# A change to a kernel

A Trainium2 kernel in raw Bass. Each change is traced through the code before it is run; then its result is given, and at the end why.

## The inputs

From the reference program:

~~~python
D_MODEL = 1024
BATCH = 1
SEQ = 256
DEPTH = 2
N_MEM = 256
EPS = 1e-6
NEG_INF = -1e30
MOBA_HEADS = 8
MOBA_HEAD_DIM = 64
MOBA_WIDTH = MOBA_HEADS * MOBA_HEAD_DIM
MOBA_BLOCK = 256
MOBA_TOPK = 3
MOBA_Q_CHUNK = 32
ROPE_THETA = 10000.0
SSM_WIDTH = 512
SSM_GROUP = 16
SSM_GROUPS = SSM_WIDTH // SSM_GROUP
SSM_STATE = 64
DT_MIN = 1e-3
DT_MAX = 1e-1
GDN_HEADS = 4
GDN_HEAD_DIM = 128
GDN_WIDTH = GDN_HEADS * GDN_HEAD_DIM
GDN_CONV = 4
GDN_CHUNK = 64
XA_HEADS = 4
XA_HEAD_DIM = 128
XA_WIDTH = XA_HEADS * XA_HEAD_DIM
D_FF = 2816
N_EXPERTS = 8
TOP_K = 2
N_DENSE = (DEPTH + 1) // 2
N_MOE = DEPTH // 2
N_BRANCH = 3
IN_SIZES = (MOBA_WIDTH, MOBA_WIDTH, MOBA_WIDTH,
            SSM_WIDTH,
            GDN_WIDTH, GDN_WIDTH, GDN_WIDTH,
            GDN_HEADS, GDN_HEADS,
            GDN_WIDTH,
            D_MODEL, D_MODEL, D_MODEL)
D_IN = 3 * MOBA_WIDTH + SSM_WIDTH + 4 * GDN_WIDTH + 2 * GDN_HEADS + N_BRANCH * D_MODEL
~~~

The reference program's inputs, by name, type and shape:

~~~text
x: float32 [1, 256, 1024]
mem: float32 [1, 256, 1024]
positions: int32 [1, 256]
norm_mix: float32 [2, 1024]
w_in: float32 [2, 1024, 7176]
ssm_a_re: float32 [2, 32, 64]
ssm_a_im: float32 [2, 32, 64]
ssm_log_dt: float32 [2, 32]
ssm_b_re: float32 [2, 32, 64, 16]
ssm_b_im: float32 [2, 32, 64, 16]
ssm_c_re: float32 [2, 32, 16, 64]
ssm_c_im: float32 [2, 32, 16, 64]
ssm_d: float32 [2, 512]
ssm_w_glu: float32 [2, 512, 2048]
gdn_conv: float32 [2, 4, 1536]
gdn_a_log: float32 [2, 4]
gdn_dt_bias: float32 [2, 4]
gdn_norm: float32 [2, 128]
w_up_moba: float32 [2, 512, 1024]
w_up_gdn: float32 [2, 512, 1024]
w_out: float32 [2, 1024, 1024]
norm_xa: float32 [2, 1024]
norm_mem: float32 [2, 1024]
xa_wq: float32 [2, 1024, 512]
xa_wk: float32 [2, 1024, 512]
xa_wv: float32 [2, 1024, 512]
xa_wo: float32 [2, 512, 1024]
norm_ffn: float32 [2, 1024]
ffn_w_gate: float32 [1, 1024, 2816]
ffn_w_up: float32 [1, 1024, 2816]
ffn_w_down: float32 [1, 2816, 1024]
moe_w_router: float32 [1, 1024, 8]
moe_w_gate: float32 [1, 8, 1024, 2816]
moe_w_up: float32 [1, 8, 1024, 2816]
moe_w_down: float32 [1, 8, 2816, 1024]
norm_final: float32 [1024]
~~~

## The kernel

This version passes the check below. Parts that the changes do not touch are left out, as marked.

~~~python
import math
from contextlib import ExitStack
import concourse.bass as bass
from concourse import mybir
def hybrid_trunk(nc: bass.Bass, x_d, mem_d, positions_d, norm_mix_d, w_in_d, a_re_d, a_im_d, log_dt_d,
                 b_re_d, b_im_d, c_re_d, c_im_d, ssm_d_d, w_glu_d, conv_d, a_log_d, dt_bias_d,
                 gdn_norm_d, w_up_moba_d, w_up_gdn_d, w_out_d, norm_xa_d, norm_mem_d, wq_d, wk_d, wv_d,
                 wo_d, norm_ffn_d, ffn_gate_d, ffn_up_d, ffn_down_d, router_d, moe_gate_d, moe_up_d,
                 moe_down_d, norm_final_d, out_d):
    F32 = mybir.dt.float32
    I32 = mybir.dt.int32
    ALU = mybir.AluOpType
    ACT = mybir.ActivationFunctionType
    AX = mybir.AxisListType
    P = 128
    SEQ, D = x_d.shape[1], x_d.shape[2]
    DEPTH = w_in_d.shape[0]
    NT = SEQ // P
    KD = D // P
    W = w_up_moba_d.shape[1]
    KW = W // P
    EPS = 1e-6
# ... lines 23 to 29 stand in the diff
    D_FF = ffn_gate_d.shape[2]
    FC = 256
# ... lines 32 to 68 left out
    U_GLU, U_UPM, U_WK, U_WV, U_UPG, U_OUT, U_WQ, U_WO = 14, 16, 17, 18, 19, 20, 22, 23
# ... lines 70 to 91 left out
    with ctx:
        def sb(name, shape, dt=F32):
            return ctx.enter_context(nc.sbuf_tensor(name, shape, dt))
# ... lines 95 to 98 left out
        def sem(name):
            return ctx.enter_context(nc.semaphore(name))
# ... lines 101 to 103 left out
            def take(self, *shape):
                n = int(math.prod(shape))
                v = self.buf[:, self.at:self.at + n]
                self.at += n
                assert self.at <= self.end, (self.at, self.end)
                if len(shape) > 1:
                    names = "abcd"[:len(shape)]
                    v = v.rearrange(f"p ({' '.join(names)}) -> p {' '.join(names)}",
                                    **{n_: s for n_, s in zip(names, shape)})
                return v
# ... lines 114 to 121 left out
        v_tok = sb("v_tok", [P, NT, W])
# ... lines 123 to 139 left out
        ident = sb("ident", [P, P])
        ones = sb("ones", [P, P])
# ... lines 142 to 148 stand in the diff
        steps = sb("steps", [P, SEQ])
        before = sb("before", [P, P])
# ... lines 151 to 153 left out
        gnorm_bc = sb("gnorm_bc", [P, DEPTH, GD])
# ... lines 155 to 164 left out
        st = sb("st", [P, 112])
# ... lines 166 to 175 left out
        ss, rstd = st[:, 0:2], st[:, 2:4]
        mx, nm, rs = st[:, 4:8], st[:, 8:12], st[:, 12:16]
# ... lines 178 to 184 stand in the diff
        half_rstd, sq_rstd, x_scale, x_neg = (st[:, 96 + 2 * i:98 + 2 * i] for i in range(4))
        row_rstd = s5c[:, 4:12, :].rearrange("p a n -> p (a n)")
# ... lines 187 to 204 left out
        mqT, mkT = rm.take(KW, SEQ), rm.take(KW, SEQ)
        m_oT = rm.take(KW, SEQ)
# ... lines 207 to 209 left out
        glu_y = [rm.take(512) for _ in range(2)]
# ... lines 211 to 239 stand in the diff
        memnT = hT[:, :, :]
# ... lines 241 to 246 left out
        x_mx, x_nm, x_rs = (st[:, 16 + i * XH * NT:16 + (i + 1) * XH * NT] for i in range(3))
# ... lines 248 to 342 left out
        B = [ctx.enter_context(nc.psum_tensor(f"bank{i}", [P, 512], F32)) for i in range(8)]
# ... lines 344 to 370 left out
        up_ps, up_used = sem("up_ps"), sem("up_used")
# ... lines 372 to 386 stand in the diff
        mg_ready, mg_ps, wo_ps, wo_used = sem("mg_ready"), sem("mg_ps"), sem("wo_ps"), sem("wo_used")
# ... lines 388 to 613 left out
        def _(pool):
            chain = [0]
            def link(ins):
                chain[0] += 1
                ins.then_inc(pool_chain, 1)
                pool.wait_ge(pool_chain, chain[0])
            def keep(v, pattern, base, cm):
                link(nc.gpsimd.affine_select(out=v, in_=v, pattern=pattern, base=base, channel_multiplier=cm,
                                             compare_op=ALU.is_ge, fill=0.0))
# ... lines 623 to 640 left out
            nc.gpsimd.memset(st[:, :], 0.0).then_inc(consts, 1)
            with nc.allow_non_contiguous_dma("one position per partition"):
                pool.dma_start(pos_i[:, :], positions_d[0].rearrange("(t p) -> p t", p=P)).then_inc(tables_in, 16)
            for l in range(DEPTH):
                pool.dma_start(small_bc[:, l, 0, :], a_log_d[l:l + 1, :].to_broadcast([P, GH])).then_inc(tables_in, 16)
                pool.dma_start(small_bc[:, l, 1, :], dt_bias_d[l:l + 1, :].to_broadcast([P, GH])).then_inc(tables_in, 16)
                pool.dma_start(gnorm_bc[:, l, :], gdn_norm_d[l:l + 1, :].to_broadcast([P, GD])).then_inc(tables_in, 16)
# ... lines 648 to 650 left out
            nc.gpsimd.tensor_copy(rows[96:128, 1, :].rearrange("p (g s) -> p g s", g=2),
                                  dtr[96:128, :].unsqueeze(2).to_broadcast([32, 2, 64])).then_inc(consts, 1)
# ... lines 653 to 661 stand in the diff
            link(nc.gpsimd.memset(wide, 0.0))
            for k in range(6):
# ... lines 664 to 666 left out
                keep(q, [[-2 * b, P // (2 * b)], [0, b]], -b, 1)
# ... lines 668 to 674 stand in the diff
                                               pattern=[[-1, P]], base=0, channel_multiplier=1,
                                               compare_op=ALU.is_ge, fill=NEG)
# ... lines 677 to 692 left out
            for l in range(DEPTH):
# ... lines 694 to 710 left out
                pool.wait_ge(glu_ps, 4 * (l + 1))
# ... lines 712 to 723 stand in the diff
                    for e in range(1, NE):
# ... lines 725 to 750 left out
        def _(act):
            chain = [0]
            def link(ins):
                chain[0] += 1
                ins.then_inc(act_chain, 1)
                act.wait_ge(act_chain, chain[0])
# ... lines 757 to 782 left out
            def evac_norm(n, dst, gain, at, done, banks=range(4)):
                for b in banks:
                    act.wait_ge(norm_ps, 4 * n + b + 1)
                    for i in range(2):
# ... lines 787 to 789 left out
                        else:
                            last = nc.scalar.activation(dst[:, k, :], B[4 + b][:, i * SEQ:(i + 1) * SEQ], ACT.Copy,
                                                        scale=gain[:, at + k:at + k + 1])
# ... lines 793 to 876 left out
            for l in range(DEPTH):
# ... lines 878 to 912 left out
                def late_out(n_):
                    for t in range(NT):
# ... lines 915 to 924 left out
                        nc.scalar.activation(gates[:, t, g * 512:(g + 1) * 512], src, ACT.Tanh,
                                             scale=half_rstd[:, t:t + 1]).then_inc(fill_evac, 1)
# ... lines 927 to 944 left out
                def moba_exp(h):
# ... lines 946 to 951 left out
                    nc.scalar.activation(p[:, P:3 * P], p[:, P:3 * P], ACT.Exp, bias=nm[:, o + 1:o + 2],
                                         scale=MD ** -0.5, accum_out=rs[:, o + 1:o + 2]).then_inc(ms_exp, 1)
# ... lines 954 to 987 left out
                def first_taps(js):
                    for j in js:
                        nc.scalar.activation(cv[:, j, :], raw[:, j, 0:SEQ], ACT.Copy,
                                             scale=p_conv[:, 48 * l + j:48 * l + j + 1]).then_inc(cv_tap, 1)
                def conv_tanh(i):
                    act.wait_ge(cv_pre, 3 * l + i + 1)
                    nc.scalar.activation(silu_tmp[i], cv[:, 4 * i:4 * i + 4, :].rearrange("p c n -> p (c n)"), ACT.Tanh,
                                         scale=0.5).then_inc(cv_th, 1)
# ... lines 996 to 999 left out
                for k in range(KD):
                    nc.scalar.activation(memnT[:, k, :], memT[:, k, :], ACT.Copy,
                                         scale=gain_mem[:, l * KD + k:l * KD + k + 1]).then_inc(memn_ready, 1)
                act.wait_ge(g_z, l + 1)
                nc.scalar.activation(ealog, small_bc[:, l, 0, :], ACT.Exp)
                link(nc.scalar.activation(gate_e, gate_e, ACT.Exp, scale=-1.0))
                nc.scalar.activation(gate_e, gate_e, ACT.Ln, bias=eps_col[:, 2:3]).then_inc(g_ln, 1)
                nc.scalar.activation(beta.rearrange("p (t h) -> p t h", t=NT),
                                     ab.rearrange("p (t c h) -> p t c h", t=NT, c=2)[:, :, 1, :],
                                     ACT.Tanh, scale=0.5).then_inc(gate_tanh, 1)
# ... lines 1010 to 1012 left out
                for i in range(4):
                    act.wait_ge(cv_ready, 3 * l + i // 2 + 1)
# ... lines 1015 to 1018 left out
                for i in range(4):
                    act.wait_ge(cv_ss, 4 * l + i + 1)
                    r_ = rq[i]
                    last = nc.scalar.activation(r_, B[4 + i][:, :], ACT.Ln, bias=eps_col[:, 1:2])
                link(last)
# ... lines 1024 to 1044 stand in the diff
                                     scale=0.5).then_inc(gate_tanh, 1)
                for k in range(6):
                    for t in range(NT) if k > 0 else ():
                        n = (6 * l + k) * NT + t
                        act.wait_ge(w_ps, n + 1)
                        nc.scalar.activation(W_lvl[:, t], B[t][:, 0:GH * GL].rearrange("p (h n) -> p h n", h=GH),
                                             ACT.Copy).then_inc(w_evac, 1)
                    if k == 0:
# ... lines 1053 to 1078 stand in the diff
                        unit_split_hi(l, U_OUT, [0])
                    act.wait_ge(og_ps, NT * l + t + 1)
# ... lines 1081 to 1090 left out
                if l % 2 == 1:
                    act.dma_start(gain_bc, norm_ffn_d[l:l + 1, :].to_broadcast([P, D])).then_inc(gain_in, 16)
# ... lines 1093 to 1126 left out
                if l == DEPTH - 1:
                    act.dma_start(gain_out, norm_final_d.rearrange("(a n) -> a n", a=1).to_broadcast([P, D])).then_inc(gain_in, 16)
# ... lines 1129 to 1136 left out
                if l % 2 == 0:
                    for b in range(4):
                        act.wait_ge(norm_ps, 4 * n + b + 1)
                        for i in range(2):
                            k = 2 * b + i
                            last = nc.scalar.activation(fx[:, HI, k, :], B[4 + b][:, i * SEQ:(i + 1) * SEQ], ACT.Copy,
                                                        scale=gain_ffn[:, l * KD + k:l * KD + k + 1])
# ... lines 1144 to 1263 left out
        def _(dve):
            V = nc.vector
            chain = [0]
            def link(ins):
                chain[0] += 1
                ins.then_inc(dve_chain, 1)
                dve.wait_ge(dve_chain, chain[0])
# ... lines 1271 to 1280 left out
            def unit_split_lo(l, j, groups):
                for i in groups:
                    m = FIRST_SPLIT[j] + i
                    dve.wait_ge(split_hi, unit_splits(l) + m + 1)
                    V.tensor_tensor(unit_lo(j, i), unit_raw(j, i), unit_hi(l, m).bitcast(F32), ALU.subtract).then_inc(split_lo, 1)
# ... lines 1286 to 1338 left out
            for l in range(DEPTH):
# ... lines 1340 to 1550 left out
                V.scalar_tensor_tensor(gate_e, gate_z, -1.0, gate_z, ALU.mult, ALU.max).then_inc(g_z, 1)
# ... lines 1552 to 1571 left out
                def decay_steps():
                    dve.wait_ge(g_ln, l + 1)
# ... lines 1574 to 1577 left out
                    last.then_inc(g_step, 1)
                    dve.wait_ge(gate_tanh, 2 * l + 1)
                    V.tensor_scalar(beta, beta, 0.5, 0.5, ALU.mult, ALU.add)
                def silu(i):
                    dve.wait_ge(cv_th, 3 * l + i + 1)
                    c4 = cv[:, 4 * i:4 * i + 4, :].rearrange("p c n -> p (c n)")
                    V.scalar_tensor_tensor(c4, silu_tmp[i], 1.0, c4, ALU.add, ALU.mult).then_inc(cv_ready, 1)
                for i in range(4):
                    if i > 0:
                        taps(i, range(8))
                    if i == 3:
                        silu(0)
# ... lines 1590 to 1592 left out
                silu(1)
                dve.wait_ge(gc_ps, l + 1)
                V.tensor_copy(gcum, B[3][:, 0:NT * GH]).then_inc(gc_sb, 1)
# ... lines 1596 to 1602 stand in the diff
                for w in range(1, 4):
# ... lines 1604 to 1667 stand in the diff
                            ps = B[t][:, 0:GH * GL].rearrange("p (h n) -> p h n", h=GH)
# ... lines 1669 to 1687 stand in the diff
                    dve.wait_ge(og_rs, NT * l + t + 1)
                    for h in range(GH):
                        j = t * GH + h
# ... lines 1691 to 1712 stand in the diff
                    V.tensor_tensor(g_r[LO][:, :, at], B[4 + t][:, :].rearrange("p (k n) -> p k n", n=P),
                                    g_r[HI][:, :, at].bitcast(F32), ALU.subtract).then_inc(x_lo, 1)
                normed(0)
                square_sums(1)
# ... lines 1717 to 1719 left out
                unit_split_lo(l, U_OUT, range(2))
# ... lines 1721 to 1732 left out
                for b in range(4):
                    dve.wait_ge(x_hi, xs_base(l) + X_MG + b + 1)
                    V.tensor_tensor(merged_r[LO][:, 2 * b:2 * b + 2, :], B[4 + b][:, :].rearrange("p (c n) -> p c n", n=SEQ),
                                    merged_r[HI][:, 2 * b:2 * b + 2, :].bitcast(F32), ALU.subtract).then_inc(x_lo, 1)
# ... lines 1737 to 2023 left out
        def _(pe):
# ... lines 2025 to 2089 left out
            for l in range(DEPTH):
# ... lines 2091 to 2311 left out
                def memory_values(t, ks):
                    w = slot(U_WV)[:, 0:4096].rearrange("p (k w) -> p k w", w=512)
                    for k in ks:
                        last = mm(B[2 + t][:, :], memnT[:, k, t * P:(t + 1) * P], w[:, k, :],
                                  start=k == 0, stop=k == KD - 1)
                    if k == KD - 1:
                        last.then_inc(xk_ps, 1)
                pe.wait_ge(ms_exp, MH * (l + 1))
                pe.wait_ge(g_step, l + 1)
                mm(B[3][:, 0:NT * GH], cum_mask[:, :], gstep, start=True, stop=True).then_inc(gc_ps, 1)
# ... lines 2322 to 2328 left out
                for t in range(NT):
                    pe.wait_ge(g_diag, NT * l + t + 1)
                    mm(B[t][:, :], ones[:, :], gdiag[:, t].rearrange("p h n -> p (h n)"), start=True,
                       stop=True).then_inc(row_ps, 1)
                pe.wait_ge(gc_sb, l + 1)
                memory_keys(1, 3)
                pe.wait_ge(cv_rs, 4 * (l + 1))
# ... lines 2336 to 2368 stand in the diff
                        else:
                            pe.wait_ge(xz_ready, n - NT + 1)
                        for h, b, r_ in blocks:
                            last = mm(B[t][r_, h * GL:(h + 1) * GL], M_lvl[k][r_, t, h, :], XZ[r_, t, 1, h, :],
# ... lines 2373 to 2426 stand in the diff
                    for h in range(GH):
                        last = tr(B[4 + t][:, h * P:(h + 1) * P], o_tok[:, t, h, :], ident[:, :])
                    last.then_inc(og_ps, 1)
                    if t == 0:
                        memory_values(1, [6])
                    if t == 1:
                        up(U_UPG, g_r, 8 * l + 4, None, [1], UP_ORDER)
# ... lines 2434 to 2708 left out
~~~

## The check

Each version is built for the chip and then run in the instruction-level simulator with its race detector on. The run must end, and the outputs must be finite and agree with the reference within bounds. A version can fail by a data race, a semaphore race, a deadlock, NaN or inf, wrong values, a read of memory that it has not written, or a refusal by the build. The simulator fills memory that was never written with NaN and refuses most reads of bytes that still belong to an earlier tile.

## Change 1, to the kernel above

~~~diff
--- before.py
+++ after.py
@@ -23,7 +23,6 @@
     NEG = -1e30
     MH, MD = 8, 64
     GH, GD, GL = 4, 128, 64
-    NCHUNK = SEQ // GL
     XH, XD = 4, 128
     NS5 = 16
     NQ = 4
@@ -142,7 +141,7 @@
         cum_mask = sb("cum_mask", [P, P])
         level_mask = sb("level_mask", [P, 6, GL])
         ident2 = sb("ident2", [P, GL])
-        causal2 = sb("causal2", [P, GL])
+        later_neg = sb("later_neg", [P, P])
         causal = sb("causal", [P, 3 * P])
         pad_at = next_at()
         b_pad = sb("b_pad", [P, 2, NS5, 2, 16])
@@ -178,7 +177,7 @@
         ab = st[:, 16:32]
         gate_z, gate_e = st[:, 32:40], st[:, 40:48]
         gcum, beta = st[:, 48:56], st[:, 56:64]
-        bexp = st[:, 64:72]
+        gsuf = st[:, 64:68]
         gstep = st[:, 80:88]
         ealog = st[:, 88:92]
         mem_ss, mem_rstd = st[:, 92:94], st[:, 94:96]
@@ -211,29 +210,32 @@
         gl_tmp = [rm.take(512) for _ in range(2)]
         rg = Region(phase, PH)
         cv = rg.take(12, SEQ)
-        k_tok = rg.take(NT, GH, GD)
-        kbeg = rg.take(NT, GH, GD)
-        vbeta = rg.take(NT, GH, GD)
-        kdec = rg.take(NT, GH, GD)
-        e_row = rg.take(NT, GH, P)
-        dec_buf, decT_buf, qkT_buf = rg.take(NT, GH, P), rg.take(NT, GH, P), rg.take(NT, GH, P)
+        o_tok = rg.take(NT, GH, GD)
+        k_rs = rg.take(NT, GH, GD)
+        v_s = rg.take(NT, GH, GD)
+        off_buf = rg.take(NT, GH, GD)
+        D4 = rg.take(4, GH, P)
+        decT = rg.take(4, GH, P)
         def compact(v):
             return v.rearrange("p (t h n) -> p t h n", t=NT, h=GH)
         def flat(v):
             return v.rearrange("p t h n -> p (t h n)")
         HB = NT * GH * GL
-        dec, decT, qkT = (compact(flat(v)[:, 0:HB]) for v in (dec_buf, decT_buf, qkT_buf))
-        vn = rg.take(GH, GD)
-        wT = dec_buf
-        o_tok, g_oT = k_tok, kbeg.rearrange("p t h d -> p (t h d)").rearrange("p (k n) -> p k n", k=KW)
+        vn0 = rg.take(GH, GD)
+        v1r, vn1 = (v_tok[:, t, :].rearrange("p (h n) -> p h n", h=GH) for t in range(NT))
+        A10T = decT[:, 3]
+        Zf = D4[:, 0:NT]
+        A21 = flat(off_buf)[:, HB:2 * HB].rearrange("p (t h n) -> p t h n", t=NT, h=GH)
+        TT, T10, T11 = 0, 1, 2
+        DIAG = (TT, T11)
         XZ = uT[:, :, :].rearrange("p q n -> p (q n)").rearrange("p (t a h n) -> p t a h n", t=NT, a=2, h=GH)
-        state = v_tok[:, :, :].rearrange("p t (h n) -> p t h n", h=GH)
-        rq = [flat(v)[:, j * 512:(j + 1) * 512] for v in (kbeg, vbeta) for j in range(2)]
+        rq = [flat(v)[:, j * 512:(j + 1) * 512] for v in (k_rs, v_s) for j in range(2)]
         halves = [spare_half(i // 2, i % 2) for i in range(6)]
-        A_low, W_lvl, DTm, Dcl = (compact(halves[i][:, j * HB:(j + 1) * HB]) for i in (0, 3) for j in range(2))
+        A_low, W_lvl = (compact(halves[0][:, j * HB:(j + 1) * HB]) for j in range(2))
+        dec = compact(halves[3][:, 0:HB])
         M_lvl = [compact(halves[(1, 2, 4)[k // 2]][:, (k % 2) * HB:(k % 2 + 1) * HB]) for k in range(6)]
         gdiag = compact(halves[5])
-        silu_tmp = [halves[i] for i in (3, 5, 2)]
+        silu_tmp = [halves[3], halves[5], flat(o_tok)]
         square_tmp = [halves[i][:, j * 512:(j + 1) * 512] for i in (4, 0) for j in range(2)]
         rx = Region(phase, PH)
         xnT = rx.take(KD, SEQ)
@@ -372,15 +374,15 @@
         glu_ps, glu_th, glu_used = sem("glu_ps"), sem("glu_th"), sem("glu_used")
         cv_tap, cv_pre, cv_th, cv_ready, cv_sq, cv_ss, cv_rs, kq_ready = (
             sem(n) for n in ("cv_tap", "cv_pre", "cv_th", "cv_ready", "cv_sq", "cv_ss", "cv_rs", "kq_ready"))
-        g_z, gate_tanh, g_ln, g_step, gc_ps, gc_sb, g_bexp, g_diag, row_ps = (
-            sem(n) for n in ("g_z", "gate_tanh", "g_ln", "g_step", "gc_ps", "gc_sb", "g_bexp", "g_diag", "row_ps"))
-        dec_in, dec_ready, kv_ps, kv_evac, kk_ps, a_ready, qk_ready = (
-            sem(n) for n in ("dec_in", "dec_ready", "kv_ps", "kv_evac", "kk_ps", "a_ready", "qk_ready"))
+        g_z, gate_tanh, g_ln, g_step, gc_ps, gc_sb, g_diag, row_ps = (
+            sem(n) for n in ("g_z", "gate_tanh", "g_ln", "g_step", "gc_ps", "gc_sb", "g_diag", "row_ps"))
+        dec_in, dec_ready, vt_ps, vt_evac, kk_ps, a_ready, qk_ps, qk_ready = (
+            sem(n) for n in ("dec_in", "dec_ready", "vt_ps", "vt_evac", "kk_ps", "a_ready", "qk_ps", "qk_ready"))
         xz_init, m_ready, w_ps, w_evac, xz_ps, xz_ready = (
             sem(n) for n in ("xz_init", "m_ready", "w_ps", "w_evac", "xz_ps", "xz_ready"))
-        uw_in, uw_ps, w_done, qd_ready = (sem(n) for n in ("uw_in", "uw_ps", "w_done", "qd_ready"))
-        vn_ps, vn_ready, o_ps, su_ps, s_ready, o_evac = (
-            sem(n) for n in ("vn_ps", "vn_ready", "o_ps", "su_ps", "s_ready", "o_evac"))
+        v6_ps, w6_evac, z6_ps, zf_ready = (sem(n) for n in ("v6_ps", "w6_evac", "z6_ps", "zf_ready"))
+        vn_ps, vn_ready, r_ps, v1_ready, o_ps, o_evac = (
+            sem(n) for n in ("vn_ps", "vn_ready", "r_ps", "v1_ready", "o_ps", "o_evac"))
         diag_ready, row_rstd_ps = sem("diag_ready"), sem("row_rstd_ps")
         og_ss, og_rs, og_ready, og_ps = sem("og_ss"), sem("og_rs"), sem("og_ready"), sem("og_ps")
         x_hi, x_lo = sem("x_hi"), sem("x_lo")
@@ -653,9 +655,6 @@
             pool.wait_ge(consts, 3)
             link(nc.gpsimd.memset(cum_mask[:, :], 1.0))
             keep(cum_mask[:, :], [[1, P]], 0, -1)
-            cm2 = cum_mask[:, :].rearrange("p (a b) -> p a b", b=GL)
-            keep(cm2, [[-GL, P // GL], [0, GL]], 0, 1)
-            keep(cm2, [[GL, P // GL], [0, GL]], GL - 1, -1)
             link(nc.gpsimd.memset(before[:, :], 1.0))
             keep(before[:, :], [[1, P]], -1, -1)
             wide = phase[:, 8192:8192 + 6 * P].rearrange("p (k n) -> p k n", n=P)
@@ -668,7 +667,7 @@
                 keep(q, [[2 * b, P // (2 * b)], [0, b]], 2 * b - 1, -1)
             link(nc.gpsimd.tensor_tensor(level_mask[:, :, :], wide[:, :, 0:GL], wide[:, :, GL:P], ALU.add))
             link(nc.gpsimd.tensor_tensor(ident2[:, :], ident[:, 0:GL], ident[:, GL:P], ALU.add))
-            link(nc.gpsimd.tensor_tensor(causal2[:, :], cum_mask[:, 0:GL], cum_mask[:, GL:P], ALU.add))
+            link(nc.gpsimd.tensor_scalar(later_neg[:, :], cum_mask[:, :], -NEG, NEG, ALU.mult, ALU.add))
             link(nc.gpsimd.memset(causal[:, :], 0.0))
             for at in (0, 2 * P):
                 last = nc.gpsimd.affine_select(out=causal[:, at:at + P], in_=causal[:, at:at + P],
@@ -712,12 +711,17 @@
                 for t in range(NT):
                     nc.gpsimd.tensor_copy(XZ[:, t].rearrange("p a h n -> p (a h) n"),
                                           ident2[:, :].unsqueeze(1).to_broadcast([P, 2 * GH, GL])).then_inc(xz_init, 1)
-                pool.wait_ge(a_ready, l + 1)
+                pool.wait_ge(a_ready, 2 * l + 1)
                 for k in range(6):
                     for t in range(NT):
                         nc.gpsimd.tensor_tensor(M_lvl[k][:, t], A_low[:, t],
                                                 level_mask[:, k, :].unsqueeze(1).to_broadcast([P, GH, GL]),
                                                 ALU.mult).then_inc(m_ready, 1)
+                pool.wait_ge(m_ready, 6 * NT * (l + 1))
+                pool.wait_ge(dec_ready, 3 * (l + 1))
+                for t in range(NT):
+                    nc.gpsimd.memset(Zf[GL:P, t, :, 0:GL], 0.0).then_inc(xz_init, 1)
+                pool.wait_ge(xz_init, 2 * NT * (l + 1))
                 if l == 0:
                     pool.wait_ge(wo_ps, 4)
                     link(nc.gpsimd.memset(h_e, 0.0))
@@ -1024,21 +1028,16 @@
                 for i in (2, 3, 0, 1):
                     r_ = rq[i]
                     nc.scalar.activation(r_, r_, ACT.Exp, scale=-0.5).then_inc(cv_rs, 1)
-                act.wait_ge(gc_sb, l + 1)
-                nc.scalar.activation(bexp, gcum, ACT.Exp).then_inc(g_bexp, 1)
-                act.wait_ge(dec_in, NT * (l + 1))
-                for t in range(NT):
-                    nc.scalar.activation(dec[:, t], Dcl[:, t], ACT.Exp, scale=-1.0).then_inc(dec_ready, 1)
-                for t in range(NT):
-                    nc.scalar.activation(e_row[:, t], B[t][:, :].rearrange("p (h n) -> p h n", h=GH),
-                                         ACT.Exp).then_inc(dec_ready, 1)
-                    nc.scalar.activation(decT[:, t], DTm[:, t], ACT.Exp).then_inc(dec_ready, 1)
+                act.wait_ge(dec_in, 3 * l + 1)
+                nc.scalar.activation(dec[:, :], dec[:, :], ACT.Exp, scale=-1.0).then_inc(dec_ready, 1)
                 conv_tanh(2)
-                for t in range(NT):
-                    act.wait_ge(kv_ps, 4 * l + t + 1)
-                    nc.scalar.activation(k_tok[:, t], B[4 + t][:, :].rearrange("p (h n) -> p h n", h=GH),
-                                         ACT.Copy).then_inc(kv_evac, 1)
+                act.wait_ge(dec_in, 3 * l + 2)
+                nc.scalar.activation(A21[GL:P], A21[GL:P], ACT.Exp, scale=-1.0).then_inc(dec_ready, 1)
                 keys_copy(1)
+                def values_turned(t):
+                    act.wait_ge(vt_ps, NT * l + t + 1)
+                    nc.scalar.activation(v_s[:, t], B[3 if t == 0 else 7][:, :].rearrange("p (h n) -> p h n", h=GH),
+                                         ACT.Copy, scale=0.5).then_inc(vt_evac, 1)
                 act.wait_ge(row_ps, NT * (l + 1))
                 nc.scalar.activation(gdiag.rearrange("p t h n -> p (t h n)"),
                                      z_tok[:, :, :].rearrange("p t n -> p (t n)"), ACT.Tanh,
@@ -1053,26 +1052,32 @@
                         act.wait_ge(w_ps, (6 * l + 1) * NT)
                     if k in (0, 2, 4):
                         unit_split_hi(l, U_UPG, [k // 2])
+                    if k in (0, 2):
+                        values_turned(k // 2)
+                    if k == 1:
+                        act.wait_ge(dec_in, 3 * (l + 1))
+                        nc.scalar.activation(decT[:, 0:3], D4[:, 0:3], ACT.Exp).then_inc(dec_ready, 1)
+                for t in range(NT):
+                    act.wait_ge(v6_ps, NT * l + t + 1)
+                    nc.scalar.activation(W_lvl[0:GL, t], B[t][0:GL, 0:GH * GL].rearrange("p (h n) -> p h n", h=GH),
+                                         ACT.Copy).then_inc(w6_evac, 1)
                 unit_split_hi(l, U_UPG, [3])
-                for t in range(NT):
-                    act.wait_ge(uw_ps, NT * l + t + 1)
-                    for b in range(2):
-                        last = nc.scalar.activation(wT[:, t, :, b * GL:(b + 1) * GL],
-                                                    B[6 * t + b][:, 0:GH * GL].rearrange("p (h n) -> p h n", h=GH),
-                                                    ACT.Copy, scale=-1.0)
-                    last.then_inc(w_done, 1)
                 def norm_factor(t):
                     act.wait_ge(og_ss, NT * l + t + 1)
                     z_t = gate_z[:, t * GH:(t + 1) * GH]
                     link(nc.scalar.activation(z_t, z_t, ACT.Ln, scale=1.0 / GD, bias=eps_col[:, 0:1]))
                     nc.scalar.activation(z_t, z_t, ACT.Exp, scale=-0.5).then_inc(og_rs, 1)
-                for c in range(NCHUNK):
-                    rows_ = slice((c % 2) * GL, (c % 2 + 1) * GL)
-                    act.wait_ge(o_ps, NCHUNK * l + c + 1)
-                    nc.scalar.activation(o_tok[rows_, c // 2], B[5 + c % 2][rows_, :].rearrange("p (h n) -> p h n", h=GH),
+                def out_copy(t):
+                    act.wait_ge(o_ps, NT * l + t + 1)
+                    nc.scalar.activation(o_tok[:, t], B[7 - t][:, :].rearrange("p (h n) -> p h n", h=GH),
                                          ACT.Copy).then_inc(o_evac, 1)
-                    if c == 2:
-                        norm_factor(0)
+                act.wait_ge(vn_ps, NT * l + 1)
+                nc.scalar.activation(vn0, B[0][:, :].rearrange("p (h n) -> p h n", h=GH), ACT.Copy).then_inc(vn_ready, 1)
+                out_copy(0)
+                act.wait_ge(vn_ps, NT * l + 2)
+                nc.scalar.activation(vn1, B[0][:, :].rearrange("p (h n) -> p h n", h=GH), ACT.Copy).then_inc(vn_ready, 1)
+                norm_factor(0)
+                out_copy(1)
                 for t in range(NT):
                     if t == 1:
                         norm_factor(1)
@@ -1596,7 +1601,8 @@
                 dve.wait_ge(gc_sb, l + 1)
                 gc3 = gcum.rearrange("p (t h) -> p t h", t=NT)
                 be3 = beta.rearrange("p (t h) -> p t h", t=NT)
-                bx3 = bexp.rearrange("p (t h) -> p t h", t=NT)
+                def per_token(s3, t):
+                    return s3[:, t, :].unsqueeze(2).to_broadcast([P, GH, P])
                 for t in range(NT):
                     V.tensor_tensor(gdiag[:, t], ident[:, :].unsqueeze(1).to_broadcast([P, GH, P]),
                                     gc3[:, t, :].unsqueeze(2).to_broadcast([P, GH, P]), ALU.mult).then_inc(g_diag, 1)
@@ -1604,64 +1610,76 @@
                     taps(w, range(8, 12))
                 for t in range(NT):
                     dve.wait_ge(row_ps, NT * l + t + 1)
+                    row = B[t][:, :].rearrange("p (h n) -> p h n", h=GH)
+                    if t == 0:
+                        link(V.tensor_tensor(gsuf, gc3[:, 0, :], row[:, :, P - 1], ALU.subtract))
+                    else:
+                        V.tensor_tensor(D4[:, T10], row, gsuf.unsqueeze(2).to_broadcast([P, GH, P]), ALU.subtract)
+                    last = V.tensor_tensor(D4[:, DIAG[t]], row, per_token(gc3, t), ALU.subtract)
+                link(last)
+                for t in range(NT):
                     for b in range(2):
                         r_ = slice(b * GL, (b + 1) * GL)
-                        last = V.tensor_tensor(DTm[r_, t], B[t][r_, :].rearrange("p (h n) -> p h n", h=GH)[:, :, r_],
-                                               gc3[r_, t, :].unsqueeze(2).to_broadcast([GL, GH, GL]), ALU.subtract)
-                    link(last)
-                    link(V.tensor_scalar(Dcl[:, t], DTm[:, t], 0.0, None, ALU.max))
-                    V.tensor_scalar(DTm[:, t], DTm[:, t], 0.0, None, ALU.min).then_inc(dec_in, 1)
+                        last = V.tensor_scalar(dec[r_, t], D4[r_, DIAG[t], :, r_], 0.0, None, ALU.max)
+                last.then_inc(dec_in, 1)
+                for t in range(NT):
+                    last = V.tensor_scalar(A21[GL:P, t], D4[GL:P, DIAG[t], :, 0:GL], 0.0, None, ALU.max)
+                last.then_inc(dec_in, 1)
                 for n, i in enumerate((2, 3, 0, 1)):
                     dve.wait_ge(cv_rs, 4 * l + n + 1)
                     r_ = rq[i]
                     c2 = cv[:, 2 * i:2 * i + 2, :].rearrange("p c n -> p (c n)")
                     V.scalar_tensor_tensor(c2, r_, GD ** -0.5 if i < 2 else 1.0, c2, ALU.mult, ALU.mult).then_inc(kq_ready, 1)
-                silu(2)
-                def per_token(s3, t):
-                    return s3[:, t, :].unsqueeze(2).to_broadcast([P, GH, GD])
                 def heads(v):
                     return v.rearrange("p t h n -> p (t h) n")
                 be2 = beta.unsqueeze(2).to_broadcast([P, NT * GH, GL])
-                dve.wait_ge(g_bexp, l + 1)
-                link(V.tensor_tensor(bexp, bexp, beta, ALU.mult))
                 dve.wait_ge(kk_ps, 2 * l + 1)
-                dve.wait_ge(dec_ready, 3 * NT * l + NT)
+                dve.wait_ge(dec_ready, 3 * l + 1)
                 link(V.tensor_tensor(heads(A_low), B[6][:, :].rearrange("p (h n) -> p h n", n=GL), heads(dec), ALU.mult))
                 V.tensor_tensor(heads(A_low), heads(A_low), be2, ALU.mult).then_inc(a_ready, 1)
-                for t in range(NT):
-                    dve.wait_ge(kv_ps, 4 * l + 2 + t + 1)
-                    V.scalar_tensor_tensor(vbeta[:, t], B[4 + t][:, :].rearrange("p (h n) -> p h n", h=GH), 0.5,
-                                           per_token(be3, t), ALU.mult, ALU.mult).then_inc(uw_in, 1)
+                silu(2)
                 gz = gdiag.rearrange("p t h n -> p (t h) n")
+                def qk_decayed(i):
+                    dve.wait_ge(qk_ps, 4 * l + i + 2)
+                    if i == 0:
+                        dve.wait_ge(dec_ready, 3 * (l + 1))
+                        V.tensor_tensor(decT[:, T11], B[3][:, :].rearrange("p (h n) -> p h n", h=GH), decT[:, T11],
+                                        ALU.mult).then_inc(qk_ready, 1)
+                    else:
+                        v = decT[:, TT:T10 + 1, 2 * i - 2:2 * i, :].rearrange("p a h n -> p h a n")
+                        V.tensor_tensor(v, B[5 + i][:, :].rearrange("p (h a n) -> p h a n", h=2, a=2), v,
+                                        ALU.mult).then_inc(qk_ready, 1)
                 def beside_level(k):
                     if k == 0:
-                        dve.wait_ge(dec_ready, 3 * NT * (l + 1))
-                        link(V.tensor_tensor(heads(decT), heads(decT), causal2[:, :].unsqueeze(1).to_broadcast([P, NT * GH, GL]),
-                                             ALU.mult))
-                        dve.wait_ge(kk_ps, 2 * l + 2)
-                        V.tensor_tensor(heads(qkT), B[7][:, :].rearrange("p (h n) -> p h n", n=GL), heads(decT),
+                        dve.wait_ge(kk_ps, 2 * (l + 1))
+                        dve.wait_ge(dec_ready, 3 * l + 2)
+                        a21 = heads(A21)[GL:P]
+                        link(V.tensor_tensor(a21, B[7][GL:P, :].rearrange("p (h n) -> p h n", n=GL), a21, ALU.mult))
+                        V.tensor_tensor(a21, a21, be2[GL:P], ALU.mult).then_inc(a_ready, 1)
+                        for t in range(NT):
+                            d = D4[:, DIAG[t]]
+                            last = V.scalar_tensor_tensor(d, d, 0.0, later_neg[:, :].unsqueeze(1).to_broadcast([P, GH, P]),
+                                                          ALU.min, ALU.add)
+                        last.then_inc(dec_in, 1)
+                    if k == 2:
+                        dve.wait_ge(dec_ready, 3 * (l + 1))
+                        dve.wait_ge(qk_ps, 4 * l + 1)
+                        V.tensor_tensor(A10T, B[6][:, :].rearrange("p (h n) -> p h n", h=GH), decT[:, T10],
                                         ALU.mult).then_inc(qk_ready, 1)
+                        dve.wait_ge(qk_ready, 4 * l + 1)
+                    if k >= 3:
+                        qk_decayed(k - 3)
                     if k == 1:
-                        for t in range(NT):
-                            dve.wait_ge(kv_evac, NT * l + t + 1)
-                            V.tensor_tensor(kbeg[:, t], k_tok[:, t], per_token(bx3, t), ALU.mult)
-                            V.tensor_tensor(kdec[:, t], k_tok[:, t],
-                                            decT[:, t, :, GL - 1].unsqueeze(2).to_broadcast([P, GH, GD]), ALU.mult)
-                    if k == 2:
-                        for t in range(NT):
-                            qc = cv[:, 0:4, t * P:(t + 1) * P]
-                            V.tensor_tensor(qc, qc, e_row[:, t], ALU.mult).then_inc(qd_ready, 1)
-                    if k == 3:
                         dve.wait_ge(gate_tanh, 2 * l + 2)
                         V.scalar_tensor_tensor(gz, gz, 1.0, z_tok[:, :, :].rearrange("p t (h n) -> p (t h) n", h=GH),
                                                ALU.add, ALU.mult)
-                    if k == 4:
+                    if k == 2:
                         V.scalar_tensor_tensor(gz, gz, 0.5, gnorm_bc[:, l, :].unsqueeze(1).to_broadcast([P, NT * GH, GD]),
                                                ALU.mult, ALU.mult)
                 for k in range(6):
                     for t in range(NT):
                         if k == 0:
-                            dve.wait_ge(xz_init, NT * l + t + 1)
+                            dve.wait_ge(xz_init, 2 * NT * l + t + 1)
                             dve.wait_ge(m_ready, 6 * NT * l + t + 1)
                             V.tensor_tensor(XZ[:, t, 0], XZ[:, t, 0], M_lvl[0][:, t], ALU.subtract)
                             dve.wait_ge(w_ps, 6 * NT * l + t + 1)
@@ -1669,19 +1687,34 @@
                             V.tensor_tensor(XZ[:, t, 1], XZ[:, t, 1], ps, ALU.subtract).then_inc(xz_ready, 1)
                             continue
                         dve.wait_ge(xz_ps, (5 * l + k - 1) * NT + t + 1)
-                        a0 = 0 if k < 5 else 1
-                        v = XZ[:, t, a0:2].rearrange("p a h n -> p (a h n)")
-                        V.tensor_tensor(v, v, B[4 + t][:, a0 * GH * GL:2 * GH * GL], ALU.subtract).then_inc(xz_ready, 1)
-                    if k in (1, 3, 5):
+                        v = XZ[:, t].rearrange("p a h n -> p (a h n)")
+                        V.tensor_tensor(v, v, B[4 + t][:, :], ALU.subtract).then_inc(xz_ready, 1)
+                    if k in (1, 3):
                         unit_split_lo(l, U_UPG, [k // 2])
                     for t in range(NT):
                         dve.wait_ge(xz_ready, (6 * l + k) * NT + t + 1)
-                    beside_level(k)
-                unit_split_lo(l, U_UPG, [3])
-                sq_buf = vbeta.rearrange("p t h n -> p (t h) n")
+                    if k < 5:
+                        beside_level(k)
+                def by_beta(t, r_):
+                    return be3[r_, t, :].unsqueeze(2).to_broadcast([GL, GH, GL])
+                for t in range(NT):
+                    for b in range(2):
+                        r_ = slice(b * GL, (b + 1) * GL)
+                        V.tensor_tensor(Zf[r_, t, :, r_], XZ[r_, t, 1], by_beta(t, r_), ALU.mult)
+                for t in range(NT):
+                    dve.wait_ge(z6_ps, NT * l + t + 1)
+                    V.scalar_tensor_tensor(Zf[0:GL, t, :, GL:P], B[4 + t][0:GL, 0:GH * GL].rearrange("p (h n) -> p h n", h=GH),
+                                           -1.0, by_beta(t, slice(0, GL)), ALU.mult, ALU.mult).then_inc(zf_ready, 1)
+                beside_level(5)
+                dve.wait_ge(r_ps, l + 1)
+                dve.wait_ge(vt_evac, NT * (l + 1))
+                V.tensor_tensor(v1r, v_s[:, 1], B[1][:, :].rearrange("p (h n) -> p h n", h=GH),
+                                ALU.subtract).then_inc(v1_ready, 1)
+                unit_split_lo(l, U_UPG, [2])
+                sq_buf = v_s.rearrange("p t h n -> p (t h) n")
                 def square_sums(t):
                     hs = slice(t * GH, (t + 1) * GH)
-                    dve.wait_ge(o_evac, NCHUNK * l + 2 * t + 2)
+                    dve.wait_ge(o_evac, NT * l + t + 1)
                     link(V.tensor_tensor(sq_buf[:, hs], o_tok[:, t], o_tok[:, t], ALU.mult))
                     V.tensor_reduce(gate_z[:, hs], sq_buf[:, hs], AX.X, ALU.add).then_inc(og_ss, 1)
                 def normed(t):
@@ -1691,22 +1724,8 @@
                         last = V.scalar_tensor_tensor(o_tok[:, t, h, :], o_tok[:, t, h, :], gate_z[:, j:j + 1], gz[:, j, :],
                                                       ALU.mult, ALU.mult)
                     last.then_inc(og_ready, 1)
-                for c in range(NCHUNK):
-                    n, t, off = NCHUNK * l + c, c // 2, (c % 2) * GL
-                    rows_ = slice(off, off + GL)
-                    dve.wait_ge(vn_ps, n + 1)
-                    V.tensor_copy(vn[rows_], B[c % 2][rows_, :].rearrange("p (h n) -> p h n", h=GH)).then_inc(vn_ready, 1)
-                    if c < NCHUNK - 1:
-                        new, old = state[:, (c + 1) % 2], state[:, c % 2]
-                        if c > 0:
-                            eg = e_row[:, t, :, off + GL - 1].unsqueeze(2).to_broadcast([P, GH, GD])
-                            dve.wait_ge(s_ready, n - l)
-                            link(V.tensor_tensor(new, old, eg, ALU.mult))
-                        dve.wait_ge(su_ps, (NCHUNK - 1) * l + c + 1)
-                        su = B[7][:, :].rearrange("p (h n) -> p h n", h=GH)
-                        (V.tensor_tensor(new, new, su, ALU.add) if c > 0 else V.tensor_copy(new, su)).then_inc(s_ready, 1)
-                    if c == 2:
-                        square_sums(0)
+                square_sums(0)
+                unit_split_lo(l, U_UPG, [3])
                 def turned_rest(t):
                     dve.wait_ge(x_hi, xs_base(l) + X_G + t + 1)
                     at = slice(t * P, (t + 1) * P)
@@ -2336,33 +2355,61 @@
                 pe.wait_ge(kq_ready, 4 * l + 2)
                 for t in range(NT):
                     for h in range(GH):
-                        last = tr(B[4 + t][:, h * P:(h + 1) * P], cv[:, 4 + h, t * P:(t + 1) * P], ident[:, :])
-                    last.then_inc(kv_ps, 1)
-                for a, bank in ((4, 6), (0, 7)):
-                    if a == 0:
+                        for b in range(2):
+                            at, j = slice(t * P + b * GL, t * P + (b + 1) * GL), t * GH + h
+                            last = mm(B[6][b * GL:(b + 1) * GL, j * GL:(j + 1) * GL], cv[:, 4 + h, at], cv[:, 4 + h, at],
+                                      start=True, stop=True)
+                last.then_inc(kk_ps, 1)
+                for t in range(NT):
+                    for h in range(GH):
+                        j, mid = t * GH + h, t * P + GL
+                        last = mm(B[7][GL:P, j * GL:(j + 1) * GL], cv[:, 4 + h, mid:mid + GL], cv[:, 4 + h, t * P:mid],
+                                  start=True, stop=True)
+                last.then_inc(kk_ps, 1)
+                def turn_values(t):
+                    bank = B[3 if t == 0 else 7]
+                    for h in range(GH):
+                        last = tr(bank[:, h * P:(h + 1) * P], cv[:, 8 + h, t * P:(t + 1) * P], ident[:, :])
+                    last.then_inc(vt_ps, 1)
+                def cross_keys():
+                    for h in range(GH):
+                        last = mm(B[6][:, h * P:(h + 1) * P], cv[:, 4 + h, 0:P], cv[:, 4 + h, P:SEQ], start=True, stop=True)
+                    last.then_inc(qk_ps, 1)
+                def query_keys(i):
+                    if i == 0:
+                        for h in range(GH):
+                            last = mm(B[3][:, h * P:(h + 1) * P], cv[:, 4 + h, P:SEQ], cv[:, h, P:SEQ], start=True, stop=True)
+                    else:
+                        for j in range(2):
+                            h = 2 * i - 2 + j
+                            last = mm(B[5 + i][:, j * SEQ:(j + 1) * SEQ], cv[:, 4 + h, 0:P], cv[:, h, :], start=True, stop=True)
+                    last.then_inc(qk_ps, 1)
+                def beside_products(k):
+                    if k == 0:
+                        pe.wait_ge(cv_ready, 3 * (l + 1))
+                        turn_values(0)
+                    if k == 1:
+                        cross_keys()
+                        pe.wait_ge(a_ready, 2 * (l + 1))
+                        turn_values(1)
+                    if k == 2:
                         pe.wait_ge(kq_ready, 4 * (l + 1))
-                    for t in range(NT):
-                        for h in range(GH):
-                            for b in range(2):
-                                at, j = slice(t * P + b * GL, t * P + (b + 1) * GL), t * GH + h
-                                last = mm(B[bank][b * GL:(b + 1) * GL, j * GL:(j + 1) * GL], cv[:, 4 + h, at], cv[:, a + h, at],
-                                          start=True, stop=True)
-                    last.then_inc(kk_ps, 1)
-                pe.wait_ge(cv_ready, 3 * (l + 1))
-                for t in range(NT):
-                    pe.wait_ge(kv_evac, NT * l + t + 1)
-                    for h in range(GH):
-                        last = tr(B[4 + t][:, h * P:(h + 1) * P], cv[:, 8 + h, t * P:(t + 1) * P], ident[:, :])
-                    last.then_inc(kv_ps, 1)
+                        pe.wait_ge(vt_evac, NT * l + 1)
+                        query_keys(0)
+                    if k == 3:
+                        pe.wait_ge(qk_ready, 4 * l + 1)
+                        query_keys(1)
+                    if k == 4:
+                        pe.wait_ge(vt_evac, NT * (l + 1))
+                        query_keys(2)
                 blocks = [(h, b, slice(b * GL, (b + 1) * GL)) for h in range(GH) for b in range(2)]
                 for k in range(6):
                     for t in range(NT):
                         n = (6 * l + k) * NT + t
                         pe.wait_ge(m_ready, n + 1)
                         if k == 0:
-                            pe.wait_ge(xz_init, NT * l + t + 1)
-                            pe.wait_ge(dec_in, NT * (l + 1))
-                            pe.wait_ge(dec_ready, 3 * NT * (l + 1))
+                            pe.wait_ge(xz_init, 2 * NT * l + t + 1)
+                            pe.wait_ge(dec_in, 3 * l + 1)
                             pe.wait_ge(xk_sb, 6 * l + 2)
                             if t == 0:
                                 arrived(l, U_WV)
@@ -2373,54 +2420,49 @@
                                       start=True, stop=True)
                         last.then_inc(w_ps, 1)
                     for t in range(NT) if k > 0 else ():
-                        if k == 1:
-                            pe.wait_ge(uw_in, NT * (l + 1))
                         pe.wait_ge(w_evac, (5 * l + k - 1) * NT + t + 1)
-                        for h, b, r_ in blocks if k < 5 else ():
+                        for h, b, r_ in blocks:
                             mm(B[4 + t][r_, h * GL:(h + 1) * GL], W_lvl[r_, t, h, :], XZ[r_, t, 0, h, :],
                                start=True, stop=True)
                         for h, b, r_ in blocks:
                             last = mm(B[4 + t][r_, (GH + h) * GL:(GH + h + 1) * GL], XZ[r_, t, 0, h, :], W_lvl[r_, t, h, :],
                                       start=True, stop=True)
                         last.then_inc(xz_ps, 1)
-                    memory_values(0, ([0], [1], [2, 3], [4], [5, 6], [7])[k])
-                pe.wait_ge(qk_ready, l + 1)
-                pe.wait_ge(qd_ready, NT * (l + 1))
+                    beside_products(k)
+                    memory_values(0, [k])
                 for t in range(NT):
                     pe.wait_ge(xz_ready, (6 * l + 5) * NT + t + 1)
-                    for h, b, r_ in blocks:
-                        last = mm(B[6 * t + b][:, h * GL:(h + 1) * GL], kbeg[r_, t, h, :], XZ[r_, t, 1, h, :], start=True, stop=True)
-                    last.then_inc(uw_ps, 1)
-                    memory_values(1, [t])
-                pe.wait_ge(w_done, NT * (l + 1))
-                pe.wait_ge(qd_ready, NT * (l + 1))
-                for c in range(NCHUNK):
-                    n, t, off = NCHUNK * l + c, c // 2, (c % 2) * GL
-                    rows_ = slice(off, off + GL)
-                    S = state[:, c % 2]
-                    if c > 0:
-                        pe.wait_ge(s_ready, (NCHUNK - 1) * l + c)
                     for h in range(GH):
-                        u = B[c % 2][rows_, h * P:(h + 1) * P]
-                        last = mm(u, XZ[rows_, t, 1, h, :], vbeta[rows_, t, h, :], start=True, stop=c == 0)
-                        if c > 0:
-                            last = mm(u, wT[:, t, h, rows_], S[:, h, :], start=False, stop=True)
-                    last.then_inc(vn_ps, 1)
-                    if c < NCHUNK - 1:
-                        memory_values(1, [2 + c])
-                    pe.wait_ge(vn_ready, n + 1)
-                    if c < NCHUNK - 1:
-                        for h in range(GH):
-                            last = mm(B[7][:, h * P:(h + 1) * P], kdec[rows_, t, h, :], vn[rows_, h, :], start=True, stop=True)
-                        last.then_inc(su_ps, 1)
-                    if c >= 2:
-                        pe.wait_ge(o_evac, NCHUNK * l + c - 1)
+                        last = mm(B[t][0:GL, h * GL:(h + 1) * GL], A21[GL:P, t, h, :], XZ[GL:P, t, 1, h, :], start=True, stop=True)
+                    last.then_inc(v6_ps, 1)
+                memory_values(0, [6])
+                for t in range(NT):
+                    pe.wait_ge(w6_evac, NT * l + t + 1)
                     for h in range(GH):
-                        o = B[5 + c % 2][rows_, h * P:(h + 1) * P]
-                        if c > 0:
-                            mm(o, cv[:, h, t * P + off:t * P + off + GL], S[:, h, :], start=True, stop=False)
-                        last = mm(o, qkT[rows_, t, h, :], vn[rows_, h, :], start=c == 0, stop=True)
-                    last.then_inc(o_ps, 1)
+                        last = mm(B[4 + t][0:GL, h * GL:(h + 1) * GL], XZ[0:GL, t, 0, h, :], W_lvl[0:GL, t, h, :], start=True, stop=True)
+                    last.then_inc(z6_ps, 1)
+                memory_values(0, [7])
+                pe.wait_ge(xz_init, 2 * NT * (l + 1))
+                def head_products(bank, a, b, start=True, stop=True):
+                    for h in range(GH):
+                        last = mm(bank[:, h * P:(h + 1) * P], a[:, h, :], b[:, h, :],
+                                  start=start and (stop or h == 0), stop=stop and (start or h == GH - 1))
+                    return last
+                pe.wait_ge(zf_ready, NT * l + 1)
+                head_products(B[0], Zf[:, 0], v_s[:, 0]).then_inc(vn_ps, 1)
+                pe.wait_ge(qk_ready, 4 * (l + 1))
+                memory_values(1, [0])
+                pe.wait_ge(vn_ready, NT * l + 1)
+                head_products(B[1], A10T, vn0).then_inc(r_ps, 1)
+                head_products(B[7], decT[:, TT], vn0).then_inc(o_ps, 1)
+                head_products(B[6], decT[:, T10], vn0, stop=False)
+                pe.wait_ge(v1_ready, l + 1)
+                pe.wait_ge(zf_ready, NT * (l + 1))
+                head_products(B[0], Zf[:, 1], v1r).then_inc(vn_ps, 1)
+                memory_values(1, [1])
+                pe.wait_ge(vn_ready, NT * (l + 1))
+                head_products(B[6], decT[:, T11], vn1, start=False).then_inc(o_ps, 1)
+                memory_values(1, [2, 3, 4])
                 memory_values(1, [5])
                 for t in range(NT):
                     pe.wait_ge(og_ready, NT * l + t + 1)
~~~

### Trace

1. Hunks in order.
- NCHUNK goes; `causal2` [P,64] becomes `later_neg` [P,128] (256 bytes more per partition); `bexp` becomes `gsuf` at st 64:68.
- Region `rg` is recut (`o_tok, k_rs, v_s, off_buf, D4, decT, vn0`); `v1r`/`vn1` lie on `v_tok`, `Zf` on `D4[:,0:2]`, `A21` on `off_buf`, `silu_tmp[2]` on `o_tok`, `dec` on halves[3].
- Semaphores are renamed. Pool: `cum_mask` is no longer cut in 64-blocks, `later_neg` is built, `a_ready` counts 2 per layer, and `Zf` zeroing counts in `xz_init`.
- ACT: new exps, `values_turned`, w6 copy, vn0/vn1 and output copies.
- DVE: D4, A21, masks, qk products, Zf, v1r.
- PE: kk/A21 products, transposes, cross keys, query keys, v6/z6, `head_products`. Two 128-token tiles replace four chunks and a state.

2. Space. Old `rg`: 3072 + 4·1024 + 1024 + 3·1024 + 512 = 11776. New: 3072 + 4·1024 + 2048 + 2048 + 512 = 11776. The same total. `rq` moves from (kbeg, vbeta) to (k_rs, v_s), both at 4096..6144. `silu_tmp[2]` needs 4·256 = 1024 columns, and `flat(o_tok)` has 1024.

3. Does `o_tok`, written by `conv_tanh(2)`, overlap live phase data? That ACT write follows `dec_in` 3l+1, which follows both `row_ps`, so PE reads before `row_ps` and DVE reads before that point are finished. Left-out lines hold the other regions' readers; nothing printed reads there later. `out_copy` overwrites `o_tok` only after `o_ps`, behind PE's `cv_ready` 3(l+1) from `silu(2)`.

4. Decay algebra. With `cum_mask` kept where n ≥ p, gcum is a cumulative sum over 128 tokens. D4[TT] = g0[n]−g0[p]. `gsuf` = g0[p]−g0[127] is linked before use, and T10 = g1[n] − gsuf = g1[n]+g0[127]−g0[p], correct for tile 0 to tile 1. `later_neg` = cum·1e30 − 1e30 is 0 or −1e30, so exp gives 0 below the diagonal, no inf. T10 needs no mask, since every key there is earlier.

5. `dec_in` and `dec_ready` each count 3 per layer. dec_in 1 (dec), 2 (A21), 3 (masked D4), all DVE; dec_ready 1, 2, 3, all ACT. B[0], B[1] are read by DVE before dec_in 1, and PE's first write there waits `dec_in, 3 * l + 1`. ACT no longer reads B[t] there, so dropping PE's `dec_ready` wait loses nothing.

6. `a_ready`: the first increment follows the B[6] product, the second the B[7] product (linked). Pool waits 2l+1 for M. PE's `cross_keys` into B[6] comes after k=1's `m_ready`, which Pool gives after that wait, so DVE's read of B[6] is over. `turn_values(1)` into B[7] waits 2(l+1).

7. Bank 3: is `turn_values(0)` early against the memory keys? It follows k=0's `xk_sb, 6 * l + 2`. Then `query_keys(0)` waits vt_evac 1, and `memory_values(1, [0])` waits qk_ready 4(l+1), after DVE's read of B[3]. Bank 6: cross keys, read at beside_level(2); `query_keys(1)` waits qk_ready 4l+1; T10·vn0 waits qk_ready 4(l+1). Bank 7: vt_evac 2 before `query_keys(2)`, qk_ready 4 before TT·vn0. All closed.

8. qk_ps for l=0: 1 cross, 2 T11, 3 heads 0–1, 4 heads 2–3. DVE waits 1 at k=2, then i+2 = 2, 3, 4 at k=3, 4 and after the loop. The view `decT[:, 0:2, 2i-2:2i]` as (h a n) matches PE's j·256 blocks of [tile 0 | tile 1] queries.

9. Is there a cycle? ACT k=0 waits vt_ps 1; PE gives it after `cv_ready` 3, from `silu(2)`, which precedes the DVE loop and needs only ACT's earlier `conv_tanh(2)`. ACT k=1 waits dec_in 3 after its W copies; DVE gives it in beside_level(0), needing kk_ps 2 and dec_ready 2, both earlier. ACT k=2 waits vt_ps 2, behind a_ready 2, from beside_level(0). DVE k=2 waits dec_ready 3 (ACT k=1) and qk_ps 1 (PE k=1). PE k=3 waits qk_ready 1 (DVE k=2); k=4 waits vt_evac 2 (ACT k=2). No cycle.

10. `Zf`. Pool zeroes [64:128, 0:64] after dec_ready 3, so the exp has read D4. DVE's Zf writes follow its own dec_ready wait at k=2. Their areas are disjoint: diagonal blocks and [0:64, 64:128] against Pool's block. PE waits `xz_init, 2 * NT * (l + 1)`, 4 in layer 0, and zf_ready. Each tile of Zf is therefore written before its first matmul read.

11. Inverse. v6 gives A21ᵀ·T22ᵀ; z6 with lhsT X = T11 gives T11ᵀA21ᵀT22ᵀ; DVE applies −1 and beta on the key partition. That is the upper-right block of the transposed inverse. X must be final: the change updates both halves at k=5 too (`v = XZ[:, t]`), and PE dropped `if k < 5`. v6 writes B[t] after w_evac of k=5; z6 writes B[4+t] after xz_ready of k=5. No access to either bank overlaps.

12. xz_init, now 4 per layer: layer 1 waits for 4+t+1, after Pool's in-layer wait for 4. m_ready stays 12 per layer.

13. `v_s`: ACT writes it over rq[2], rq[3] after vt_ps; PE got there through `silu(2)`, issued after DVE's last rq read. The 0.5 matches the old vbeta factor. `v1r` overwrites v_tok only after r_ps, so earlier PE reads are complete. beta reaches v1r through Zf[:,1], so A10T rightly carries none.

14. Accumulation in B[6]: `stop=False` gives start on h=0 only. The Trainium skill's PSUM page says a starting matmul clears the bits of its whole bank over the written quadrants, and a later non-starting one overwrites where they are clear. So h=1..3 overwrite and the second call adds for all heads. Restarting per head would not break the earlier heads' data but would lose their bits; the expression `start and (stop or h == 0)` avoids that. Nothing else writes B[6] in between.

15. End chain: vn0 copy → vn_ready 1 → r, TT, T10 products → v1r → Zf[:,1] product into B[0], already evacuated → vn1 → T11. ACT takes out_copy(0), vn1, norm_factor(0), out_copy(1). DVE's square_sums(0) needs only o_evac 1, so norm_factor(0) is not stuck. sq_buf on v_s[:,0] is written after PE's read. memory_values(1) still covers 0..5 and [6], as before.

16. Operands: the new DVE pairs start in the same quadrant (64 with 64, 0 with 0), and each has at most one PSUM input. Pool touches only SBUF.

17. Weighing: the riskiest new access is Zf over D4, closed by `dve.wait_ge(dec_ready, 3 * (l + 1))` and PE's `xz_init` wait; next is the shared-bank accumulation in B[6]. No fault was found. What remains is left-out uses of removed names and unseen readers of the phase region. The forecast is a pass.

Verdict before the run: it passes the check (chance of passing: 84 in 100).

### Result

The version passed the check. It also gave the right result on a Trainium2 chip.

## Why change 1 passed

A near version failed with a data race:

~~~text
RaceCondition: Serialization hazard (Pool instruction with Q7 core 4 writing SBUF partitions 64-79 then Pool instruction with Q7 core 0 writing SBUF partitions 64-79): the earlier instruction is Pool instruction #142 and engine Pool is only synchronized with Pool instructions through #134 when the current instruction issues; two Q7 cores both reading, or both writing, the same 16 SBUF partitions at the same time can corrupt data and hang the Pool engine (seen on trn2 hardware). Make the Pool engine wait for the earlier instruction's completion before it issues the current one.
Earlier instruction:
[cut]
~~~

From that version to this one:

~~~diff
--- before.py
+++ after.py
@@ -718,7 +718,9 @@
                                                 level_mask[:, k, :].unsqueeze(1).to_broadcast([P, GH, GL]),
                                                 ALU.mult).then_inc(m_ready, 1)
+                pool.wait_ge(m_ready, 6 * NT * (l + 1))
                 pool.wait_ge(dec_ready, 3 * (l + 1))
                 for t in range(NT):
                     nc.gpsimd.memset(Zf[GL:P, t, :, 0:GL], 0.0).then_inc(xz_init, 1)
+                pool.wait_ge(xz_init, 2 * NT * (l + 1))
                 if l == 0:
                     pool.wait_ge(wo_ps, 4)
@@ -2444,5 +2446,6 @@
                 def head_products(bank, a, b, start=True, stop=True):
                     for h in range(GH):
-                        last = mm(bank[:, h * P:(h + 1) * P], a[:, h, :], b[:, h, :], start=start, stop=stop)
+                        last = mm(bank[:, h * P:(h + 1) * P], a[:, h, :], b[:, h, :],
+                                  start=start and (stop or h == 0), stop=stop and (start or h == GH - 1))
                     return last
                 pe.wait_ge(zf_ready, NT * l + 1)
~~~

The easiest place to break is Pool's new `nc.gpsimd.memset(Zf[GL:P, t, :, 0:GL], 0.0)`. Its operand starts at partition 64, so core 0 writes 64-79. The `M_lvl` multiplies just before it span all partitions, so there core 4 writes 64-79. Different bytes do not help: by the message, two Q7 cores writing the same 16 partitions at once is the hazard, and Pool must wait for the earlier instruction's completion.

`pool.wait_ge(m_ready, 6 * NT * (l + 1))` supplies that: 12 increments per layer, one per multiply. `dec_ready` comes from ACT after its level-1 `W_lvl` copies, so through PE's `m_ready` waits it stands for only the first four of Pool's twelve multiplies.

The near version lacks this wait, and its message has core 4 writing and then core 0, which fits a multiply followed by the memset. #142 is likely one of the multiplies; the cut text does not name it. The added `pool.wait_ge(xz_init, 2 * NT * (l + 1))` covers the opposite order, memset then a later full-height Pool write. That pair was not run separately.

The PSUM edit in `head_products` is a separate matter. By the Trainium skill's PSUM page, starting every head in `B[6]` would clear earlier heads' bits, so the T11 products would overwrite their T10 sums. The near run stopped at the race, so this was not run.

The trace in hindsight. The forecast was right. Steps 5 to 9 and 14 did the deciding work, on reuse of the banks, the wait order and the start flags of `B[6]`; the pass is consistent with their closings.

The trace missed one real risk. Step 10 ordered the `Zf` memset against ACT, DVE and PE but not against Pool's own multiplies, and step 17 named `dec_ready` and PE's `xz_init` wait as the closing lines. Pool's waits on `m_ready` and `xz_init` were not given their job; step 12 only counted them. The result settles step 17's doubt about left-out uses of removed names and unseen readers of the phase region, which step 3 also rested on.

To carry over. When a change adds a Pool instruction whose operand starts at a partition other than that of the Pool instructions beside it, map its cores from that start and check that Pool waits on the neighbour's completion, both before and after, even where the bytes differ.
